# A change to a kernel

A Trainium2 kernel in raw Bass. Each change is traced through the code before it is run; then its result is given, and at the end why.

## The inputs

From the reference program:

~~~python
D_MODEL = 1024
BATCH = 1
SEQ = 256
DEPTH = 2
N_MIXERS = 4
RMS_EPS = 1e-6
D_FF = ((8 * D_MODEL // 3 + 255) // 256) * 256
DA_HEAD_DIM = 64
DA_HEADS = D_MODEL // (2 * DA_HEAD_DIM)
DA_QBLOCK = 128
RT_HEADS = 4
RT_KEY_DIM = D_MODEL // RT_HEADS
RT_VAL_DIM = 2 * RT_KEY_DIM
RT_CHUNK = 128
SG_WIDTH = 3 * D_MODEL
SG_GROUPS = 8
SG_CHUNK = 128
LRU_WIDTH = ((4 * D_MODEL // 3 + 255) // 256) * 256
LRU_BLOCK = 128
LRU_BLOCKS = LRU_WIDTH // LRU_BLOCK
CONV_WIDTH = 4
RG_C = 8.0
DEPTH_2 = 1
CHUNK = 64
N_PAST_CHUNKS = 8
BAND = (N_PAST_CHUNKS + 1) * CHUNK
ATT_HEADS = 8
ATT_HEAD_DIM = 64
ATT_WIDTH = ATT_HEADS * ATT_HEAD_DIM
MAX_REL = 256
N_REL = 2 * MAX_REL + 1
DN_HEADS = 4
DN_HEAD_DIM = 128
DN_WIDTH = DN_HEADS * DN_HEAD_DIM
CONV_K = 4
D_FF_2 = 4 * D_MODEL
EPS = 1e-6
SPLITS = [ATT_WIDTH, 2 * ATT_WIDTH, 3 * ATT_WIDTH,
          3 * ATT_WIDTH + 3 * DN_WIDTH,
          3 * ATT_WIDTH + 4 * DN_WIDTH,
          3 * ATT_WIDTH + 4 * DN_WIDTH + DN_HEADS]
def setup_inputs(seed=0):
    out = dict(first_inputs(seed))
    for name, value in second_inputs(seed + 1).items():
        if name != "x":
            out[name + "_2"] = value
    return out
def setup_inputs(seed=0):
    import zlib
    import numpy as np
    out = dict(_drawn_inputs(seed))
    spreads = {}
    factors = {'ffn1_norm': 2.981,
     'ffn2_norm': 4.856,
     'da_q_gain': 2.907,
     'da_k_gain': 2.851,
     'da_subln': 3.195,
     'rt_subln': 32.218,
     'att_q_gain_2': 3.797,
     'att_k_gain_2': 3.771,
     'att_out_gain_2': 21.867,
     'dn_out_gain_2': 32.512,
     'rel_bias_2': 7.787,
     'dn_a_log_2': 5.125,
     'ffn_norm_gain_2': 8.0}
    for name, (base, spread) in spreads.items():
        noise = np.random.default_rng([zlib.crc32(name.encode()), seed]).standard_normal(out[name].shape)
        drawn = base * np.exp(spread * noise) if base else spread * noise
        out[name] = __import__('jax').numpy.asarray(drawn.astype(out[name].dtype))
    for name, factor in factors.items():
        out[name] = (out[name] * factor).astype(out[name].dtype)
    return out
~~~

## The kernel

This version passes the check below. Parts that the changes do not touch are left out, as marked.

~~~python
from contextlib import ExitStack
import numpy as np
import concourse.bass as bass
from concourse import mybir
ALU = mybir.AluOpType
ACT = mybir.ActivationFunctionType
AX_X = mybir.AxisListType.X
F32 = mybir.dt.float32
F32R = mybir.dt.float32r
P = 128
T = 256
D = 1024
KD = D // P
EPS = 1e-6
RING = 3
BLOCK = 2048
FF = 2816
FFC = FF // 256
DA_H, DA_DH = 8, 64
LAM_INIT = 0.8 - 0.6 * float(np.exp(-0.3 * 0))
RT_H, RT_DK, RT_DV = 4, 256, 512
AT_H, AT_DH, N_REL, MAX_REL = 8, 64, 513, 256
CHUNK = 64
DN_H, DN_D, CONV_K = 4, 128, 4
# ... lines 25 to 28 left out
C_IDENT = 0
# ... lines 30 to 35 left out
def constants():
# ... lines 37 to 45 left out
    for n in range(LEVELS):
        half = 1 << n
# ... lines 48 to 60 left out
def first_then_second_block(nc, A, out):
    ctx = ExitStack()
    with ctx:
        def sb(name, shape, dt=F32):
            return ctx.enter_context(nc.sbuf_tensor(name, shape, dt))
        def sem(name):
            return ctx.enter_context(nc.semaphore(name))
        raw = sb("raw", [P, RING, BLOCK])
        w_hi = sb("w_hi", [P, RING, BLOCK], F32R)
        w_lo = sb("w_lo", [P, RING, BLOCK], F32R)
        x = sb("x", [P, 2, D])
# ... lines 72 to 78 stand in the diff
        hid = sb("hid", [P, 2, 512])
        square = hid[:, :, :].rearrange("p t n -> p (t n)")
        hT_hi = sb("hT_hi", [P, 4, T], F32R)
        hT_lo = sb("hT_lo", [P, 4, T], F32R)
        ident_r = hT_lo[:, 0, 0:P]
        diag_bias = hT_hi[:, :, :].rearrange("p a (b n) -> p (a b) n", b=2)
        table = sb("table", [P, C_END])
        room = sb("room", [P, 2 * 6144])
        rstd_row = room[:, 2 * 6144 - T:2 * 6144]
# ... lines 88 to 93 stand in the diff
        out_scale = sb("out_scale", [P, 2])
        neghalf = sb("neghalf", [P, 64])
        da_gain = sb("da_gain", [P, 2])
        lam_exp = sb("lam_exp", [P, 4])
# ... lines 98 to 113 left out
        da_proj, at = carve(0, 2, 3072)
        prob, at = carve(at, 2, 2, 384)
        prob1, at = carve(at, 384)
        mixed, at = carve(at, 2, 384)
        mixT, at = carve(at, 384)
        head_out, at = carve(at, 2, P)
        da_lam, at = carve(at, 4, DA_DH)
        lam_prod, at = carve(at, 2, DA_DH)
        subln, at = carve(at, P)
        rt_q, at = carve(0, 2, D)
        rt_k, at = carve(at, 2, D)
        rt_v, at = carve(at, 2, RT_H * RT_DV)
        rt_g, at = carve(at, 2, RT_H * RT_DV)
# ... lines 127 to 136 left out
        mx_dn, at = carve(0, 3, 2, 512)
        mx_gate, at = carve(at, 2, 512)
        mx_att, at = carve(at, 3, 2, 512)
        free = at
        conv_in, at = carve(at, 12, CONV_K - 1 + T)
        conv_v, at = carve(at, 4, T)
# ... lines 143 to 151 left out
        def flat(ap):
            return ap.rearrange("p a b -> p (a b)")
# ... lines 154 to 158 left out
        dn_XT = by_pair(flat(conv_v)[:, 0:512])
        dn_LT = by_pair(xg[:, 0, 0:512])
        dn_exprow = by_pair(xg[:, 1, :])
        dn_Y = by_pair(flat(dn_khT)[:, 0:512])
        dn_val = by_pair(room[:, free:free + 1024])
        dn_kcT = [by_pair(room[:, free + 2048 + c * 512:free + 2560 + c * 512]) for c in range(2)]
        dn_state, dn_vnew = [xg[:, 0, 0:512], flat(kT[:, 4:6, :])], xg[:, 0, 512:1024]
        dn_y = room[:, 0:1024].rearrange("p (t n) -> p t n", t=2)
        sq8 = by_pair(square)
# ... lines 168 to 176 stand in the diff
        att_gain = sb("att_gain", [P, 2])
        tail_w = sb("tail_w", [P, KD, 8])
        tail_hi = sb("tail_hi", [P, KD, 8], F32R)
# ... lines 180 to 189 left out
        bank = [ctx.enter_context(nc.psum_tensor(f"bank{i}", [P, 512], F32)) for i in range(8)]
        ident = table[:, C_IDENT:C_IDENT + P]
        raw_full = [sem(f"raw_full{s}") for s in range(RING)]
        hi_ready = sem("hi_ready")
# ... lines 194 to 208 stand in the diff
        ss_ready = sem("ss_ready")
        rstd_ready = sem("rstd_ready")
        pool_chain = sem("pool_chain")
# ... lines 212 to 228 left out
        qk_sumsq = sem("qk_sumsq")
# ... lines 230 to 336 left out
        first = {}
        total = 0
        PHASES = [("ffn0", FFN_BLOCKS), ("da_in", 12), ("da_out", 4), ("ffn1", FFN_BLOCKS),
                  ("ffn2", FFN_BLOCKS), ("rt_in", 24), ("rt_out", 8), ("ffn3", FFN_BLOCKS),
                  ("mix_in", 14), ("mix_out", 4), ("ff2", 4 * FF2C)]
        for name, blocks in PHASES:
            first[name] = total
# ... lines 344 to 359 stand in the diff
                    if a not in ("da_in", "rt_in", "mix_in")]
        level = [table[:, C_LEVEL + n * CHUNK:C_LEVEL + n * CHUNK + CHUNK].unsqueeze(1).to_broadcast([P, 8, CHUNK])
                 for n in range(LEVELS)]
# ... lines 363 to 374 left out
        def _(sp):
            def claim(n, turns):
                sp.wait_ge(lo_ready, n + 1 + RING * turns)
            def load_in_pair(n, w, j, c, turns=0):
                claim(n, turns)
                rows = w.rearrange("(j k p) n -> j p k n", k=4, p=P)[j]
                dst = raw[:, n % RING, :].rearrange("p (k h n) -> p k h n", k=4, h=2)
                for h in range(2):
                    sp.dma_start(dst[:, :, h, :], rows[:, :, bass.ds(c * 256 + h * FF, 256)])\
                        .then_inc(raw_full[n % RING], 16)
            def load_in(n, w, j, col, turns=0):
                claim(n, turns)
                rows = w.rearrange("(j k p) n -> j p k n", k=4, p=P)[j]
                dst = raw[:, n % RING, :].rearrange("p (k n) -> p k n", k=4)
                for h in range(2):
                    sp.dma_start(dst[:, 2 * h:2 * h + 2, :], rows[:, 2 * h:2 * h + 2, bass.ds(col, 512)])\
                        .then_inc(raw_full[n % RING], 16)
            def load_out(n, w, r, turns=0):
                claim(n, turns)
# ... lines 394 to 404 stand in the diff
                ks = slice(2 * kh, 2 * kh + 2)
                for h in range(2):
                    sp.dma_start(dst[:, ks, h, :], rows[:, ks, h * FF:h * FF + 256])\
                        .then_inc(raw_full[0] if kh else raw_half, 16)
            def ffn(f, n0, first_loaded=False):
# ... lines 410 to 412 left out
                with sp.Fori(0, FFC - 1) as i:
# ... lines 414 to 426 left out
            def ff2(n0):
# ... lines 428 to 441 left out
            def load_da():
                for s, name in enumerate(("da_q_gain", "da_k_gain")):
                    for m in range(2):
                        sp.dma_start(da_gain[m * DA_DH:(m + 1) * DA_DH, s:s + 1],
                                      A[name].rearrange("a d -> d a")).then_inc(da_small, 16)
                sp.dma_start(da_lam[:, :, :], A["da_lambda"][0].partition_broadcast(P)).then_inc(da_small, 16)
                sp.dma_start(subln[:, :], A["da_subln"][0].partition_broadcast(P)).then_inc(da_small, 16)
                sp.dma_start(bias[:, :, :].rearrange("p h n -> p (h n)"), A["c_alibi"]).then_inc(bias_full, 16)
            def load_mix():
                w = A["w_in_2"][0].rearrange("(k p) n -> p k n", p=P)
                sp.dma_start(tail_w[:, :, :], w[:, :, 3584:3592]).then_inc(mx_small, 16)
                for dst, src in ((a_log, A["dn_a_log_2"][0]), (dt_bias, A["dn_dt_bias_2"][0])):
                    sp.dma_start(dst[:, :], src.partition_broadcast(P)).then_inc(mx_small, 16)
                for s, name in enumerate(("att_q_gain_2", "att_k_gain_2")):
                    for m in range(2):
                        sp.dma_start(att_gain[m * AT_DH:(m + 1) * AT_DH, s:s + 1],
                                      A[name].rearrange("a d -> d a")).then_inc(mx_small, 16)
            for q in range(4):
                t, cols = q % 2, slice(q // 2 * 512, q // 2 * 512 + 512)
                sp.dma_start(piece(x, q), A["x"][0, t * P:t * P + P, cols]).then_inc(x_full[q], 16)
                if q == 1:
# ... lines 463 to 485 stand in the diff
            ff2(first["ff2"])
            sp.wait_ge(x_stored, 64)
        @block.scalar
        def _(act):
            def split(n, turns=0):
                act.wait_ge(raw_full[n % RING], 32 * (n // RING + 1) + 32 * turns)
                used(act, n - RING, turns)
                act.activation(w_hi[:, n % RING, :], raw[:, n % RING, :], ACT.Copy).then_inc(hi_ready, 1)
            def norm(g, n=None):
                def squares(t):
                    if g:
                        act.wait_ge(resid_done, 4 * (g - 1) + t + 3)
                    if 2 * g + t:
# ... lines 499 to 537 stand in the diff
                act.activation(dst, bank[at + b][:, T:2 * T], ACT.Copy).then_inc(cross_ready, 1)
            def ffn(f, n0):
                cb = FFC * f
                def silu(c, i=0, at=4):
                    for b in range(4):
# ... lines 543 to 550 left out
                        else:
                            dst = (relu, relu, hid)[b][:, 0, b % 2 * T:b % 2 * T + T]
                            cross_terms(b, at, 3 * (cb + c) + b + 1 + 3 * i, dst)
                def turn(c, i=0, at=0):
                    act.wait_ge(hid_ready, 2 * (cb + c + 1) + 2 * i)
                    if at == 0:
                        used(act, n0 + 1, i)
                    act.activation(flat(hT_hi[:, at:at + 2, :]), hid[:, 0, :], ACT.Copy).then_inc(ht_hi_ready, 1)
                def row():
                    act.wait_ge(row_psum, f + 1)
                    act.activation(rstd_row, bank[4][:, 0:T], ACT.Copy).then_inc(row_ready, 1)
# ... lines 562 to 580 left out
            def ff2(n0):
                def take(c, n_j1, i=0, turns=0, at=4):
                    for b in range(4):
                        dst = relu[:, b // 2, b % 2 * T:b % 2 * T + T]
# ... lines 585 to 591 left out
                def turn(c, n, b, i=0, turns=0):
                    act.wait_ge(hid_ready, 88 + 4 * c + 2 * b + 2 + 4 * i)
                    used(act, n + b, turns)
                    act.activation(flat(hT_hi[:, 2 * b:2 * b + 2, :]), relu[:, b, :], ACT.Copy).then_inc(ht_hi_ready, 1)
# ... lines 596 to 622 left out
            def da():
# ... lines 624 to 632 left out
                def turned_q(c):
                    act.wait_ge(qk_turned, 2 * c + 1)
                    act.activation(qT[:, 2 * c:2 * c + 2, :].rearrange("p h n -> p (h n)"), bank[(6, 0, 0, 2)[c]][:, :], ACT.Copy,
                                   scale=da_gain[:, 0:1]).then_inc(qT_ready, 1)
                def exponentials(i, m):
# ... lines 638 to 640 left out
                    for b in range(2):
                        cols = slice(0, P) if b == 0 else slice(P, 384)
                        act.activation(prob[:, i % 2, m, cols], bank[6 + m][:, cols], ACT.Exp,
                                       bias=neg_max[:, i % 2, 2 * m + b:2 * m + b + 1],
                                       accum_out=p_sum[:, i % 2, 2 * m + b:2 * m + b + 1])\
# ... lines 646 to 651 left out
                def out_squares(h):
                    act.wait_ge(o_psum, h + 1)
                    for t in range(2):
# ... lines 655 to 658 left out
                        act.activation(square[:, 0:P], bank[5][:, t * P:t * P + P], ACT.Square,
                                       accum_out=head_ss[:, t:t + 1]).then_inc(o_sumsq, 1)
# ... lines 661 to 717 left out
            def rt():
                n0, n1 = first["rt_in"], first["rt_out"]
                def turned_y(h):
                    dst, _, at = rt_yT[h]
                    for t in range(2):
                        act.wait_ge(yT_psum, 2 * h + t + 1)
                        act.activation(dst[:, at:at + 4, t * P:t * P + P], by_four(bank[(6 if h else 0) + t][:, :]),
                                       ACT.Copy).then_inc(yT_hi, 1)
# ... lines 726 to 732 stand in the diff
                    if m:
                        split(n0 + 2 * m + 2)
                    if m in (6, 7):
                        for c in range(2 * (m - 6), 2 * (m - 6) + 2):
                            act.wait_ge(qk_turned, 8 + 2 * c + 1)
                            act.activation(qT[:, 2 * c:2 * c + 2, :].rearrange("p h n -> p (h n)"), bank[6][:, :],
                                           ACT.Copy).then_inc(qT_ready, 1)
# ... lines 740 to 743 left out
                    if m >= 8:
                        h = m - 8
                        act.wait_ge(o_psum, 8 + h + 1)
                        for t in range(2):
# ... lines 748 to 750 left out
                            act.activation(square[:, t * 512:t * 512 + 512], bank[4 + t][:, :], ACT.Square,
                                           accum_out=head_ss[:, t:t + 1]).then_inc(o_sumsq, 1)
# ... lines 753 to 758 left out
            def mix():
# ... lines 760 to 772 left out
                def silu(s):
                    act.wait_ge(mx_conv, 12 * s + 12)
                    act.activation(flat(conv_out[s]), flat(conv_out[s]), ACT.Silu).then_inc(mx_silu, 1)
# ... lines 776 to 780 left out
                def squares(s):
                    if s:
                        act.wait_ge(mx_dnss, 1)
                    act.wait_ge(mx_tok, 2 * s + 2)
                    act.activation(flat(sq8), flat(dn_tok[s]), ACT.Square).then_inc(mx_dnsq, 1)
                def probabilities(i):
# ... lines 787 to 789 left out
                    for b in range(2):
                        cols = slice(0, P) if b == 0 else slice(P, 384)
# ... lines 792 to 794 left out
                def turned_probabilities(h):
# ... lines 796 to 798 left out
                    act.activation(probT, bank[2][:, 0:384], ACT.Copy).then_inc(mx_PT, 1)
                def turned_output(p, b):
                    for t in range(2):
                        act.wait_ge(yT_psum, 8 + 2 * p + t + 1)
                        act.activation(xT_hi[:, 4 * p:4 * p + 4, t * P:t * P + P], by_four(bank[b + t][:, :]), ACT.Copy)\
                            .then_inc(yT_hi, 1)
                act.wait_ge(rt_decayed, 2 * RT_H)
# ... lines 806 to 812 stand in the diff
                act.dma_start(dn_gain, A["dn_out_gain_2"][0].partition_broadcast(P)).then_inc(mx_small, 16)
                act.dma_start(out_gain, A["att_out_gain_2"][0].partition_broadcast(P)).then_inc(mx_small, 16)
                dst = [mx_dn[:, m, :, :] for m in range(3)] + [mx_att[:, m, :, :] for m in range(3)] + [mx_gate]
                def read(m):
                    read_chunk(n0, 18, m, dst[m], ACT.Silu if m == 6 else ACT.Copy, mx_pair[m])
                for m in range(3):
# ... lines 819 to 821 left out
                    if m == 0:
                        act.wait_ge(mx_small, MX_SMALL)
                        act.activation(tail_hi[:, :, :], tail_w[:, :, :], ACT.Copy).then_inc(mx_tail_hi, 1)
                    read(m)
                act.wait_ge(mx_tail, 1)
                act.activation(tail_row, bank[6][0:8, 0:T], ACT.Copy).then_inc(mx_tail_sb, 1)
# ... lines 828 to 833 left out
                act.activation(conv_w[:, :], bank[7][:, 0:48], ACT.Copy).then_inc(mx_convw, 1)
                act.wait_ge(mx_convw, 1)
                act.wait_ge(mx_abs, 1)
                act.activation(ez, uu, ACT.Exp, scale=-1.0).then_inc(mx_exp, 1)
# ... lines 838 to 886 left out
                for n in range(1, LEVELS):
                    act.wait_ge(mx_Y, n)
                    act.activation(flat(dn_Y), bank[4][:, :], ACT.Copy).then_inc(mx_Ysb, 1)
# ... lines 890 to 895 left out
                for b in (1, 0):
                    if b == 0:
                        act.wait_ge(mx_vnew, 1)
                    act.activation(flat(quarter(dn_val, b)), bank[4 + b][:, :], ACT.Copy).then_inc(mx_valsb, 1)
# ... lines 900 to 908 left out
                act.activation(square[:, 0:512], bank[4][:, :], ACT.Square).then_inc(mx_osq, 1)
                turned_output(0, 0)
                act.wait_ge(mx_O, 4)
                act.activation(square[:, 512:1024], bank[5][:, :], ACT.Square).then_inc(mx_osq, 1)
                turned_output(1, 6)
                split(n1 + 3)
# ... lines 915 to 938 stand in the diff
                act.dma_start(out[0].rearrange("(t p) d -> p t d", p=P)[:, q % 2, q // 2 * 512:q // 2 * 512 + 512],
                              piece(x, q)).then_inc(x_stored, 16)
        @block.gpsimd
        def _(pool):
# ... lines 943 to 947 left out
            def norm(g):
                pool.wait_ge(ss_ready, 2 * (g + 1))
                link(pool.tensor_scalar(meansq[:, :], sumsq[:, :], 1.0 / D, EPS, ALU.mult, ALU.add))
                pool.tensor_tensor(rstd[:, :], meansq[:, :], neghalf[:, 0:2], ALU.pow).then_inc(rstd_ready, 1)
                if g in (0, 2, 3, 5):
                    pool.wait_ge(rstd_ready, g + 1)
                    pool.tensor_scalar(out_scale[:, :], rstd[:, :], 0.5, None, ALU.mult).then_inc(scale_ready, 1)
                elif g == 7:
                    pool.wait_ge(rstd_ready, g + 1)
                    pool.tensor_tensor(out_scale[:, :], rstd[:, :], rstd[:, :], ALU.mult).then_inc(scale_ready, 1)
            def split(n):
                pool.wait_ge(lo_ready, RING + n)
                pool.wait_ge(hi_ready, n + 1)
                pool.tensor_tensor(w_lo[:, n % RING, :], raw[:, n % RING, :], w_hi[:, n % RING, :].bitcast(F32),
                                   ALU.subtract).then_inc(lo_ready, 1)
# ... lines 963 to 1081 left out
        def _(dve):
# ... lines 1083 to 1091 left out
            def split(n, turns=0):
                dve.wait_ge(hi_ready, n + 1 + RING * turns)
                dve.tensor_tensor(w_lo[:, n % RING, :], raw[:, n % RING, :], w_hi[:, n % RING, :].bitcast(F32),
                                  ALU.subtract).then_inc(lo_ready, 1)
            def ff2(n0):
                def square_relu(c, i=0, at=4):
                    done = 4 * (44 + c) + 4 * i
# ... lines 1099 to 1104 left out
                def turn(c, b, i=0):
                    dve.wait_ge(ht_hi_ready, 44 + 2 * c + b + 1 + 2 * i)
                    dve.tensor_tensor(flat(hT_lo[:, 2 * b:2 * b + 2, :]), relu[:, b, :],
                                      flat(hT_hi[:, 2 * b:2 * b + 2, :]).bitcast(F32), ALU.subtract)\
                        .then_inc(ht_lo_ready, 1)
# ... lines 1110 to 1124 left out
                for b in range(2):
                    turn(FF2C - 1, b)
            def residual(phase, q, scale):
                if q < 3:
                    dve.wait_ge(acc_done, 3 * phase + q + 1)
                else:
                    used(dve, last_out[phase])
                if scale is None and q == 0:
                    dve.wait_ge(scale_ready, SCALES[phase])
                factor = out_scale[:, q % 2:q % 2 + 1] if scale is None else scale
                dve.scalar_tensor_tensor(piece(x, q), bank[q][:, :], factor, piece(x, q), ALU.mult, ALU.add)\
# ... lines 1136 to 1192 stand in the diff
            def ffn(f, n0):
                cb = FFC * f
                def hidden(c, i=0, at=4):
                    done = 4 * (cb + c) + 4 * i
                    cols = [slice(0, T), slice(T, 2 * T)]
                    for b in range(2):
                        whole(relu[:, 1, cols[b]], at, b, relu[:, 0, cols[b]], done + b + 1)
                    if at == 0:
                        dve.wait_ge(row_ready, f + 1)
                    dve.wait_ge(in_taken, done + 2)
# ... lines 1203 to 1205 left out
                    for b in range(2):
# ... lines 1207 to 1209 left out
                        dve.wait_ge(in_taken, done + b + 3)
                        dve.tensor_tensor(hid[:, 0, cols[b]], hid[:, 1, cols[b]], relu[:, 0, cols[b]], ALU.mult)\
                            .then_inc(hid_ready, 1)
                def turn(c, i=0, at=0):
                    dve.wait_ge(ht_hi_ready, cb + c + 1 + i)
                    dve.tensor_tensor(flat(hT_lo[:, at:at + 2, :]), hid[:, 0, :],
                                      flat(hT_hi[:, at:at + 2, :]).bitcast(F32), ALU.subtract).then_inc(ht_lo_ready, 1)
# ... lines 1217 to 1232 left out
            def da():
# ... lines 1234 to 1252 left out
                def mix_maps(h):
# ... lines 1254 to 1258 left out
                    for b in range(2):
                        cols = slice(0, P) if b == 0 else slice(P, 384)
# ... lines 1261 to 1264 left out
                    for b in range(2):
                        cols = slice(0, P) if b == 0 else slice(P, 384)
# ... lines 1267 to 1384 left out
            def mix():
# ... lines 1386 to 1605 left out
                for t in range(2):
                    dve.tensor_tensor(by_four(dn_y[:, t, :]), by_four(bank[4 + t][:, :]), wide(dn_rstd[:, 0, 4 * t:4 * t + 4]),
# ... lines 1608 to 1611 left out
                split(n1 + 3)
                split(n1 + 4)
            dve.sem_inc(lo_ready, RING)
# ... lines 1615 to 1629 stand in the diff
        @block.tensor
        def _(pe):
            def split_product(dst, lT_hi, lT_lo, r_hi, r_lo, start, stop):
                pe.matmul(dst, lT_hi, r_hi, start=start, stop=False)
                pe.matmul(dst, lT_hi, r_lo, start=False, stop=False)
# ... lines 1635 to 1656 stand in the diff
                        mm.then_inc(done, 1)
                mm.then_inc(wt_used, 1)
            def out_block(n, lhs, k0, start, stop, turns=0, norm=None, accs=range(4)):
                wait_block(n, turns)
                hi = w_hi[:, n % RING, :].rearrange("p (k n) -> p k n", k=2)
                lo = w_lo[:, n % RING, :].rearrange("p (k n) -> p k n", k=2)
                for q in accs:
                    if q == 3 and norm is not None:
                        turn(norm, 0)
                    tok = slice(q % 2 * P, q % 2 * P + P)
                    cols = slice(q // 2 * 512, q // 2 * 512 + 512)
                    for k in range(2):
                        mm = split_product(bank[q][:, :], lhs[0][:, k0 + k, tok], lhs[1][:, k0 + k, tok],
                                           hi[:, k, cols], lo[:, k, cols], start and k == 0, stop and k == 1)
                    if stop and q < 3:
                        mm.then_inc(acc_done, 1)
                    elif q == 3:
                        mm.then_inc(wt_used, 1)
# ... lines 1675 to 1712 stand in the diff
                    if j == 1 and b < 3:
                        mm.then_inc(in_done, 1)
                    if row is not None and b == 1:
                        pe.wait_ge(rstd_ready, norm + 1)
                        for t in range(2):
                            tr = pe.matmul(bank[4][:, t * P:t * P + P], rstd[:, t:t + 1].to_broadcast([P, P]), ident,
                                           start=t == 0, stop=t == 1)
                        tr.then_inc(row_psum, 1)
# ... lines 1721 to 1728 stand in the diff
                        pe.wait_ge(lo_half, 1)
                    for b in range(4):
                        cols = slice(b * P, b * P + P)
                        for k in (2 * kh, 2 * kh + 1):
                            pe.matmul(bank[b][:, :], hi[:, k, cols], flat(xT[:, k, :, :]), start=k == 0, stop=False)
                            mm = pe.matmul(bank[b][:, T:2 * T], lo[:, k, cols], xT_hi[:, k, :], start=False, stop=False)
# ... lines 1735 to 1755 left out
            def ff2(n0):
# ... lines 1757 to 1787 left out
            def da():
                n0 = first["da_in"]
                both = ident_r.unsqueeze(1).to_broadcast([P, 2, P])
                def out_part(h, q):
# ... lines 1792 to 1798 left out
                    cols = slice(h % 2 * D + q // 2 * 512, h % 2 * D + q // 2 * 512 + 512)
                    tok = slice(q % 2 * P, q % 2 * P + P)
# ... lines 1801 to 1806 left out
                def half_block(u, t):
# ... lines 1808 to 1815 left out
                    hi, lo = by_four(w_hi[:, n % RING, :]), by_four(w_lo[:, n % RING, :])
                    tok = slice(t * P, t * P + P)
# ... lines 1818 to 1989 left out
            def mix():
# ... lines 1991 to 2150 left out
                for s in range(2):
                    pe.wait_ge(mx_dnn, s + 1)
                    for t in range(2):
                        for h in range(4):
                            tr = pe.transpose(bank[4 + s * 2 + t][:, h * P:h * P + P], dn_tok[s][:, 4 * t + h, :], ident)
# ... lines 2156 to 2161 left out
                for b, rhs in ((4, dn_khT), (7, dn_qhT)):
                    for u in range(8):
                        for r in halves:
                            tok = slice(u // 4 * P + r.start, u // 4 * P + r.stop)
# ... lines 2166 to 2221 left out
                out_block(n1 + 1, (xT_hi, xT_lo), 2, False, False, accs=(1, 2, 3))
                pe.wait_ge(yT_lo, 8 + 4)
                out_block(n1 + 2, (xT_hi, xT_lo), 4, False, False)
                out_block(n1 + 3, (xT_hi, xT_lo), 6, False, True, norm=7)
            pe.sem_inc(wt_used, RING)
            def keep_busy(count):
                for _ in range(count):
                    pe.matmul(bank[0][0:64, 0:64], neghalf[:, :], neghalf[:, :], start=True, stop=True)
# ... lines 2230 to 2239 stand in the diff
            ffn(2, first["ffn2"])
            rt()
            ffn(3, first["ffn3"])
            mix()
            ff2(first["ff2"])
USED = ["x", "ffn1_norm", "ffn1_w_in", "ffn1_w_out", "mix_norm", "ffn2_norm", "ffn2_w_in", "ffn2_w_out",
        "da_w_in", "da_q_gain", "da_k_gain", "da_lambda", "da_subln", "da_w_out", "rt_w_in", "rt_subln",
        "rt_w_out", "mix_norm_gain_2", "w_in_2", "att_q_gain_2", "att_k_gain_2", "rel_bias_2",
        "att_out_gain_2", "dn_conv_w_2", "dn_a_log_2", "dn_dt_bias_2", "dn_out_gain_2", "w_out_2",
        "ffn_norm_gain_2", "w_ff1_2", "w_ff2_2"]
def program(nc, shapes):
    A = {}
    for name, (shape, dtype) in shapes.items():
        A[name] = nc.dram_tensor(f"in_{name}", shape, dtype, kind="ExternalInput").ap()
# ... lines 2254 to 2263 left out
~~~

## The check

Each version is built for the chip and then run in the instruction-level simulator with its race detector on. The run must end, and the outputs must be finite and agree with the reference within bounds. A version can fail by a data race, a semaphore race, a deadlock, NaN or inf, wrong values, a read of memory that it has not written, or a refusal by the build. The simulator fills memory that was never written with NaN and refuses most reads of bytes that still belong to an earlier tile. The race detector takes semaphore waits and drains, with what follows from them, as order. Queue order serves between TensorE's matmuls and transposes, except in the row-tile case below; on another engine it does not order a compute instruction's write after an earlier compute instruction's read, whatever the distance. It also counts as data races, when nothing orders them, two engines on one PSUM bank and 32-partition quadrant, reads included; two matmuls from different row tiles of one tiling mode into one bank and quadrant; and two Pool instructions in which different Q7 cores both read or both write the same 16 partitions, the cores being counted from each operand's start partition. A wait on an engine's compute instruction covers its earlier compute instructions. Most reads of SBUF or PSUM bytes last written under another tensor's name are refused, padding included.

## Change 1, to the kernel above

~~~diff
--- before.py
+++ after.py
@@ -72,7 +72,7 @@
         xg = sb("xg", [P, 2, D])
         xT = sb("xT", [P, KD, 2, T], F32R)
         xT_hi, xT_lo = xT[:, :, 0, :], xT[:, :, 1, :]
-        gains = sb("gains", [P, 2, D])
+        late = sb("late", [P, 768])
         with nc.sbuf_tensor("relu", [P, 2, 512], F32) as relu:
             pass
         off_bias = sb("off_bias", [P, 8, P], F32R)
@@ -88,6 +88,7 @@
         qT = sb("qT", [P, 8, T])
         kT = sb("kT", [P, 8, T])
         bias = sb("bias", [P, 8, T])
+        gain_cols = sb("gain_cols", [P, 64])
         sumsq = sb("sumsq", [P, 2])
         meansq = sb("meansq", [P, 2])
         rstd = sb("rstd", [P, 2])
@@ -168,9 +169,10 @@
         dn_MT = [by_pair(square[:, 0:512]), by_pair(square[:, 512:1024])]
         halves = [slice(0, CHUNK), slice(CHUNK, P)]
         att_y = mx_att[:, 0, :, :]
-        out_gain = gains[:, 0, 0:512]
-        conv_row = gains[0:CONV_K * 12, 0, 512:640]
-        dn_gain = gains[:, 0, 640:768]
+        out_gain = late[:, 0:512]
+        conv_row = late[0:CONV_K * 12, 512:640]
+        dn_gain = late[:, 640:768]
+        gain_rows = late[0:64, 0:P]
         conv_w = sb("conv_w", [P, CONV_K * 12])
         a_log = sb("a_log", [P, DN_H])
         dt_bias = sb("dt_bias", [P, DN_H])
@@ -194,15 +196,15 @@
         lo_ready = sem("lo_ready")
         wt_used = sem("wt_used")
         x_full = [sem(f"x_full{q}") for q in range(4)]
-        gain0_full = [sem("gain0_full0"), sem("gain0_full1")]
         raw_half = sem("raw_half")
         hi_half = sem("hi_half")
         lo_half = sem("lo_half")
         table_full = sem("table_full")
         gain_full = [sem("gain_full0"), sem("gain_full1")]
+        gain_psum = sem("gain_psum")
+        gain_ready = sem("gain_ready")
         acc_done = sem("acc_done")
         resid_done = sem("resid_done")
-        xg_ready = sem("xg_ready")
         xt_psum = sem("xt_psum")
         xt_hi_ready = sem("xt_hi_ready")
         xt_lo_ready = sem("xt_lo_ready")
@@ -344,16 +346,16 @@
             total += blocks
         ffn_weights = [(A["ffn1_w_in"][0], A["ffn1_w_out"][0]), (A["ffn2_w_in"][0], A["ffn2_w_out"][0]),
                        (A["ffn1_w_in"][1], A["ffn1_w_out"][1]), (A["ffn2_w_in"][1], A["ffn2_w_out"][1])]
-        norm_gains = [A["ffn1_norm"][0], A["mix_norm"][0], A["ffn2_norm"][0], A["ffn1_norm"][1],
-                      A["mix_norm"][1], A["ffn2_norm"][1], A["mix_norm_gain_2"][0],
-                      A["ffn_norm_gain_2"][0]]
+        GAIN_ROW = {0: 0, 3: 8, 1: 16, 4: 24, 2: 32, 5: 40, 6: 48, 7: 56}
         NORM_OF = {"ffn0": 0, "da_in": 1, "ffn1": 2, "ffn2": 3, "rt_in": 4, "ffn3": 5, "mix_in": 6, "ff2": 7}
         PROJ_NORM = {0: 1, 6: 4, 18: 6}
         SCALES = {0: 1, 2: 2, 3: 3, 5: 4, 7: 5}
         def piece(tensor, q):
             return tensor[:, q % 2, (q // 2) * 512:(q // 2) * 512 + 512]
-        def turned(tensor, q):
-            return tensor[:, 4 * (q // 2):4 * (q // 2) + 4, (q % 2) * P:(q % 2) * P + P]
+        def gain_of(g, k):
+            return gain_cols[:, GAIN_ROW[g] + k:GAIN_ROW[g] + k + 1]
+        def turned_x(k):
+            return bank[4 + k // 4 * 2 + k % 2][:, k % 4 // 2 * T:k % 4 // 2 * T + T]
         def by_four(ap):
             return ap.rearrange("p (k n) -> p k n", k=4)
         last_out = [first[a] + b - 1 for a, b in PHASES
@@ -394,11 +396,6 @@
                 for h in range(2):
                     sp.dma_start(raw[:, n % RING, h * D:(h + 1) * D], w[bass.ds(r * 256 + h * P, P), :])\
                         .then_inc(raw_full[n % RING], 16)
-            def load_gain(g):
-                if g >= 2:
-                    sp.wait_ge(xg_ready, 4 * (g - 1))
-                sp.dma_start(gains[:, g % 2, :], norm_gains[g].partition_broadcast(P))\
-                    .then_inc(gain_full[g % 2], 16)
             def load_first_half(kh):
                 rows = ffn_weights[0][0].rearrange("(j k p) n -> j p k n", k=4, p=P)[0]
                 dst = raw[:, 0, :].rearrange("p (k h n) -> p k h n", k=4, h=2)
@@ -463,23 +460,16 @@
                     load_first_half(0)
             load_first_half(1)
             ffn(0, first["ffn0"], first_loaded=True)
-            load_gain(1)
             load_da()
-            load_gain(2)
             for u in range(12):
                 load_in(first["da_in"] + u, A["da_w_in"][0], u % 2, da_cols[u // 2])
             out_blocks(first["da_out"], A["da_w_out"][0], 4)
-            load_gain(3)
             ffn(1, first["ffn1"])
-            load_gain(4)
             ffn(2, first["ffn2"])
             load_mix()
-            load_gain(5)
             project(first["rt_in"], A["rt_w_in"][0], 12)
             out_blocks(first["rt_out"], A["rt_w_out"][0], 8)
-            load_gain(6)
             ffn(3, first["ffn3"])
-            load_gain(7)
             for u in range(14):
                 load_in(first["mix_in"] + u, A["w_in_2"][0], u % 2, (1536, 2048, 2560, 0, 512, 1024, 3072)[u // 2])
             out_blocks(first["mix_out"], A["w_out_2"][0], 4)
@@ -499,39 +489,34 @@
                         act.wait_ge(ss_ready, 2 * g + t)
                     act.activation(square[:, :], x[:, t, :], ACT.Square, accum_out=sumsq[:, t:t + 1])\
                         .then_inc(ss_ready, 1)
-                def split_first():
-                    for kh, (full, count, done) in enumerate(((raw_half, 32, hi_half), (raw_full[0], 32, hi_ready))):
-                        act.wait_ge(full, count)
-                        at = slice(kh * 1024, kh * 1024 + 1024)
-                        act.activation(w_hi[:, 0, at], raw[:, 0, at], ACT.Copy).then_inc(done, 1)
-                for q in range(4):
-                    act.wait_ge(xt_psum, 4 * g + q + 1)
-                    act.activation(turned(xT_hi, q), by_four(bank[4 + q][:, :]), ACT.Copy)\
-                        .then_inc(xt_hi_ready, 1)
-                    if q >= 2 and g:
-                        squares(q - 2)
-                    if q == 2 and g:
-                        split(n + 2)
-                    if q == 1 and not g:
-                        split_first()
+                def split_half(n, kh):
+                    act.wait_ge(raw_full[n] if n or kh else raw_half, 32)
+                    at = slice(kh * 1024, kh * 1024 + 1024)
+                    act.activation(w_hi[:, n, at], raw[:, n, at], ACT.Copy).then_inc(hi_ready if kh else hi_half, 1)
+                def hi(half):
+                    for k in range(4 * half, 4 * half + 4):
+                        act.wait_ge(xt_psum, 8 * g + k + 1)
+                        if k % 4 >= 2:
+                            act.wait_ge(xt_lo_ready, 8 * g + k - 1)
+                        act.activation(xT_hi[:, k, :], turned_x(k), ACT.Copy, scale=gain_of(g, k)).then_inc(xt_hi_ready, 1)
                 if g == 0:
-                    split(1)
+                    act.wait_ge(gain_ready, 1)
+                    hi(0)
+                    split_half(0, 0)
+                    hi(1)
+                    split_half(0, 1)
+                    split_half(1, 0)
+                    split_half(1, 1)
                     for q in range(4):
                         act.wait_ge(x_full[q], 16)
                     squares(0)
                     squares(1)
-            def norm_whole(g, n):
-                def squares(t):
-                    act.wait_ge(resid_done, 4 * (g - 1) + t + 3)
-                    act.wait_ge(ss_ready, 2 * g + t)
-                    act.activation(square[:, :], x[:, t, :], ACT.Square, accum_out=sumsq[:, t:t + 1])\
-                        .then_inc(ss_ready, 1)
-                for q in range(4):
-                    act.wait_ge(xt_psum, 4 * g + q + 1)
-                    act.activation(turned(xT_hi, q), by_four(bank[4 + q][:, :]), ACT.Copy)\
-                        .then_inc(xt_hi_ready, 1)
-                    if q in (1, 2):
-                        squares(q - 1)
+                    return
+                act.wait_ge(gain_ready, 2)
+                hi(0)
+                squares(0)
+                squares(1)
+                hi(1)
                 split(n + 2)
             def cross_terms(b, at, ready, dst):
                 act.wait_ge(in_done, ready)
@@ -726,7 +711,7 @@
                 act.wait_ge(scores_ready, 2 * DA_H)
                 act.dma_start(bias[:, 0:RT_H, :].rearrange("p h n -> p (h n)"), A["c_decay"]).then_inc(rt_small, 16)
                 norm(4, n0)
-                act.wait_ge(xt_psum, 4 * 5)
+                act.wait_ge(qk_sumsq, 8)
                 act.dma_start(xg[:, :, :], A["rt_subln"][0].rearrange("(a h) v -> a (h v)", a=2).partition_broadcast(P))\
                     .then_inc(rt_small, 16)
                 for m in range(12):
@@ -806,7 +791,8 @@
                 act.dma_start(bias[:, :, :], bass.AP(A["rel_bias_2"].tensor, MAX_REL - (P - 1), [[1, P], [N_REL, AT_H], [1, T]]))\
                     .then_inc(mx_bias, 16)
                 norm(6, n0)
-                act.wait_ge(xg_ready, 28)
+                act.wait_ge(gain_psum, 2)
+                act.wait_ge(resid_done, 24)
                 act.dma_start(flip, A["c_flip"]).then_inc(mx_small, 16)
                 act.dma_start(conv_row, A["dn_conv_w_2"][0].rearrange("j (c p) -> (j c) p", p=P))\
                     .then_inc(mx_small, 16)
@@ -915,24 +901,27 @@
                 split(n1 + 4)
                 split(n1 + 5)
             act.sem_inc(proj_read, 6)
-            act.dma_start(gains[:, 0, 0:512], norm_gains[0][0:512].partition_broadcast(P)).then_inc(gain0_full[0], 16)
+            by_row = lambda ap: ap.rearrange("l (k p) -> (l k) p", p=P)
             act.dma_start(ident, A["c_table"][:, C_IDENT:C_IDENT + P]).then_inc(table_full, 16)
-            act.dma_start(gains[:, 0, 512:D], norm_gains[0][512:D].partition_broadcast(P)).then_inc(gain0_full[1], 16)
+            for at, name, part in ((0, "ffn1_norm", 0), (16, "mix_norm", 0), (32, "ffn2_norm", 1),
+                                   (48, "mix_norm_gain_2", 1), (56, "ffn_norm_gain_2", 1)):
+                rows = by_row(A[name])
+                act.dma_start(gain_rows[at:at + rows.shape[0], :], rows).then_inc(gain_full[part], 16)
             act.wait_ge(pool_chain, 1)
             act.activation(lam[:, :], neghalf[:, 0:1], ACT.Silu)
             norm(0)
             act.dma_start(table[:, P:], A["c_table"][:, P:]).then_inc(table_full, 16)
             ffn(0, first["ffn0"])
             da()
-            norm_whole(2, first["ffn1"])
+            norm(2, first["ffn1"])
             ffn(1, first["ffn1"])
-            norm_whole(3, first["ffn2"])
+            norm(3, first["ffn2"])
             ffn(2, first["ffn2"])
             rt()
-            norm_whole(5, first["ffn3"])
+            norm(5, first["ffn3"])
             ffn(3, first["ffn3"])
             mix()
-            norm_whole(7, first["ff2"])
+            norm(7, first["ff2"])
             ff2(first["ff2"])
             for q in range(4):
                 act.wait_ge(resid_done, 4 * (len(last_out) - 1) + q + 1)
@@ -1136,57 +1125,36 @@
                     .then_inc(resid_done, 1)
                 dve.wait_ge(resid_done, 4 * phase + q + 1)
             def norm(g, scale=None, n=None):
-                def lo(q):
-                    dve.wait_ge(xt_hi_ready, 4 * g + q + 1)
-                    dve.tensor_tensor(turned(xT_lo, q), by_four(bank[4 + q][:, :]), turned(xT_hi, q).bitcast(F32),
-                                      ALU.subtract).then_inc(xt_lo_ready, 1)
-                if g:
-                    dve.wait_ge(gain_full[g % 2], 16 * ((g + 1) // 2))
-                for q in range(4):
-                    if g:
-                        residual(g - 1, q, scale)
-                    else:
-                        dve.wait_ge(x_full[q], 16)
-                        dve.wait_ge(gain0_full[q // 2], 16)
-                    gain = gains[:, g % 2, q // 2 * 512:q // 2 * 512 + 512]
-                    dve.tensor_tensor(piece(xg, q), piece(x, q), gain, ALU.mult)\
-                        .then_inc(xg_ready, 1)
-                    if q >= 1 and g:
-                        lo(q - 1)
-                    if q == 2 and g:
-                        split(n)
-                if g:
-                    lo(3)
-                else:
-                    for q in range(4):
-                        lo(q)
-                        if q == 1:
-                            for kh, (ready, done) in enumerate(((hi_half, lo_half), (hi_ready, lo_ready))):
-                                dve.wait_ge(ready, 1)
-                                at = slice(kh * 1024, kh * 1024 + 1024)
-                                dve.tensor_tensor(w_lo[:, 0, at], raw[:, 0, at], w_hi[:, 0, at].bitcast(F32),
-                                                  ALU.subtract).then_inc(done, 1)
-                        if q == 3:
-                            split(1)
-            def norm_whole(g, scale, n):
-                def gained(q):
-                    residual(g - 1, q, scale)
-                    gain = gains[:, g % 2, q // 2 * 512:q // 2 * 512 + 512]
-                    dve.tensor_tensor(piece(xg, q), piece(x, q), gain, ALU.mult).then_inc(xg_ready, 1)
-                def lo(q):
-                    dve.wait_ge(xt_hi_ready, 4 * g + q + 1)
-                    dve.tensor_tensor(turned(xT_lo, q), by_four(bank[4 + q][:, :]), turned(xT_hi, q).bitcast(F32),
-                                      ALU.subtract).then_inc(xt_lo_ready, 1)
-                dve.wait_ge(gain_full[g % 2], 16 * ((g + 1) // 2))
-                gained(0)
-                gained(1)
+                def lo(half):
+                    for k in range(4 * half, 4 * half + 4):
+                        dve.wait_ge(xt_hi_ready, 8 * g + k + 1)
+                        dve.scalar_tensor_tensor(xT_lo[:, k, :], turned_x(k), gain_of(g, k), xT_hi[:, k, :].bitcast(F32),
+                                                 ALU.mult, ALU.subtract).then_inc(xt_lo_ready, 1)
+                def split_half(n, kh):
+                    dve.wait_ge(hi_ready if kh else hi_half, n + 1)
+                    at = slice(kh * 1024, kh * 1024 + 1024)
+                    dve.tensor_tensor(w_lo[:, n, at], raw[:, n, at], w_hi[:, n, at].bitcast(F32), ALU.subtract)\
+                        .then_inc(lo_ready if kh else lo_half, 1)
+                if g == 0:
+                    for part in range(2):
+                        dve.wait_ge(gain_psum, part + 1)
+                        cols = slice(32 * part, 32 * part + 32)
+                        dve.tensor_copy(gain_cols[:, cols], bank[3][:, cols]).then_inc(gain_ready, 1)
+                    dve.wait_ge(gain_ready, 2)
+                    lo(0)
+                    split_half(0, 0)
+                    lo(1)
+                    split_half(0, 1)
+                    split_half(1, 0)
+                    split_half(1, 1)
+                    return
+                residual(g - 1, 0, scale)
+                residual(g - 1, 1, scale)
+                residual(g - 1, 2, scale)
                 lo(0)
-                gained(2)
+                residual(g - 1, 3, scale)
+                split(n)
                 lo(1)
-                gained(3)
-                lo(2)
-                split(n)
-                lo(3)
             def whole(dst, at, b, cross, count):
                 dve.wait_ge(cross_ready, count)
                 dve.tensor_tensor(dst, bank[at + b][:, 0:T], cross, ALU.add).then_inc(in_taken, 1)
@@ -1615,15 +1583,15 @@
             norm(0)
             ffn(0, first["ffn0"])
             da()
-            norm_whole(2, 1.0, first["ffn1"] + 1)
+            norm(2, 1.0, first["ffn1"] + 1)
             ffn(1, first["ffn1"])
-            norm_whole(3, None, first["ffn2"] + 1)
+            norm(3, None, first["ffn2"] + 1)
             ffn(2, first["ffn2"])
             rt()
-            norm_whole(5, 1.0, first["ffn3"] + 1)
+            norm(5, 1.0, first["ffn3"] + 1)
             ffn(3, first["ffn3"])
             mix()
-            norm_whole(7, 1.0, first["ff2"] + 1)
+            norm(7, 1.0, first["ff2"] + 1)
             ff2(first["ff2"])
             for q in range(4):
                 residual(len(last_out) - 1, q, None)
@@ -1635,22 +1603,26 @@
                 return pe.matmul(dst, lT_lo, r_hi, start=False, stop=stop)
             def wait_block(n, turns):
                 pe.wait_ge(lo_ready, n + 1 + RING + RING * turns)
-            def turn(g, q):
-                pe.wait_ge(xg_ready, 4 * g + q + 1)
-                for k in range(4):
-                    at = (q // 2) * 512 + k * P
-                    tr = pe.transpose(bank[4 + q][:, k * P:k * P + P], xg[:, q % 2, at:at + P], ident)
-                tr.then_inc(xt_psum, 1)
+            def turn(g, half):
+                for q in (2 * half, 2 * half + 1):
+                    if g:
+                        pe.wait_ge(resid_done, 4 * (g - 1) + q + 1)
+                    else:
+                        pe.wait_ge(x_full[q], 16)
+                for k in range(4 * half, 4 * half + 4):
+                    for t in range(2):
+                        tr = pe.transpose(turned_x(k)[:, t * P:t * P + P], x[:, t, k * P:k * P + P], ident)
+                    tr.then_inc(xt_psum, 1)
             def in_block(n, j, banks, turns=0, norm=None, done=None):
                 wait_block(n, turns)
                 hi, lo = by_four(w_hi[:, n % RING, :]), by_four(w_lo[:, n % RING, :])
                 for t in range(2):
-                    if norm is not None:
-                        if norm and 2 * j + t < 3:
-                            turn(norm, 2 * j + t + 1)
-                        pe.wait_ge(xt_lo_ready, 4 * norm + 2 * j + t + 1)
+                    if norm is not None and j == 0 and t == 1:
+                        turn(norm, 1)
                     tok = slice(t * P, t * P + P)
                     for k in range(4):
+                        if norm is not None and t == 0:
+                            pe.wait_ge(xt_lo_ready, 8 * norm + 4 * j + k + 1)
                         mm = split_product(bank[banks + t][:, :], xT_hi[:, 4 * j + k, tok], xT_lo[:, 4 * j + k, tok],
                                            hi[:, k, :], lo[:, k, :], j == 0 and k == 0, j == 1 and k == 3)
                     if j == 1 and t == 0:
@@ -1675,38 +1647,24 @@
             def whole_block(n, j, at, turns=0, norm=None, free=None, row=None):
                 wait_block(n, turns)
                 hi, lo = by_four(w_hi[:, n % RING, :]), by_four(w_lo[:, n % RING, :])
-                def products(b, tok=None):
+                def products(b):
                     cols, dst = slice(b * P, b * P + P), bank[at + b]
-                    half = slice(0, T) if tok is None else slice(tok * P, tok * P + P)
-                    if tok is None:
-                        out, cross = dst[:, :], dst[:, T:2 * T]
-                    else:
-                        out = dst[:, :].rearrange("p (s n) -> p s n", s=2)[:, :, half]
-                        cross = dst[:, T + half.start:T + half.stop]
                     def upper(k):
-                        mov = flat(xT[:, 4 * j + k, :, :]) if tok is None else xT[:, 4 * j + k, :, half]
-                        return pe.matmul(out, hi[:, k, cols], mov, start=j == 0 and k == 0 and not tok,
+                        if norm is not None and b == 0:
+                            pe.wait_ge(xt_lo_ready, 8 * norm + 4 * j + k + 1)
+                        return pe.matmul(dst[:, :], hi[:, k, cols], flat(xT[:, 4 * j + k, :, :]), start=j == 0 and k == 0,
                                          stop=j == 1 and k == 3)
                     def lower(k):
-                        return pe.matmul(cross, lo[:, k, cols], xT_hi[:, 4 * j + k, half], start=False, stop=False)
+                        if norm is not None and b == 0 and j:
+                            pe.wait_ge(xt_lo_ready, 8 * norm + 4 * j + k + 1)
+                        return pe.matmul(dst[:, T:2 * T], lo[:, k, cols], xT_hi[:, 4 * j + k, :], start=False, stop=False)
                     for part in ((upper, lower) if j == 0 else (lower, upper)):
                         for k in range(4):
                             mm = part(k)
                     return mm
-                blocks = range(4)
-                if norm and j == 0:
-                    turn(norm, 1)
-                    for t in range(2):
-                        pe.wait_ge(xt_lo_ready, 4 * norm + t + 1)
-                        for b in range(2):
-                            products(b, t)
-                            if b == 0:
-                                turn(norm, 2 + t)
-                    blocks = range(2, 4)
-                    pe.wait_ge(resid_done, 4 * norm)
-                elif norm is not None:
-                    pe.wait_ge(xt_lo_ready, 4 * norm + 2 * j + 2)
-                for b in blocks:
+                for b in range(4):
+                    if norm is not None and j == 0 and b == 2:
+                        turn(norm, 1)
                     if free is not None and j == 0:
                         pe.wait_ge(in_taken, free + b + 1)
                     mm = products(b)
@@ -1721,8 +1679,9 @@
                 mm.then_inc(wt_used, 1)
             def first_block():
                 hi, lo = by_four(w_hi[:, 0, :]), by_four(w_lo[:, 0, :])
-                pe.wait_ge(xt_lo_ready, 2)
+                pe.wait_ge(gain_ready, 2)
                 for kh in range(2):
+                    pe.wait_ge(xt_lo_ready, 2 * kh + 2)
                     if kh:
                         wait_block(0, 0)
                     else:
@@ -2230,10 +2189,12 @@
             pe.wait_ge(pool_chain, 1)
             keep_busy(14)
             pe.wait_ge(table_full, 16)
-            for q in range(4):
-                turn(0, q)
-                if q % 2:
-                    keep_busy(5)
+            for part in range(2):
+                pe.wait_ge(gain_full[part], (32, 48)[part])
+                rows = slice(32 * part, 32 * part + 32)
+                pe.transpose(bank[3][:, rows], gain_rows[rows, :], ident[rows, rows]).then_inc(gain_psum, 1)
+                turn(0, part)
+                keep_busy((8, 3)[part])
             ffn(0, first["ffn0"])
             da()
             ffn(1, first["ffn1"])
~~~

### Trace

1. Hunks, in order.
- `gains` gives way to `late` [128,768]; `gain_cols` [128,64] is new; `out_gain`, `conv_row`, `dn_gain`, `gain_rows` are views of `late`.
- Semaphores: `gain0_full`, `xg_ready` go; `gain_psum`, `gain_ready` come.
- `GAIN_ROW`, `gain_of`, `turned_x(k)` (banks 4 to 7).
- SP: `load_gain` removed, with its `xg_ready` waits.
- ACT `norm`: eight scaled copies per norm, `split_half`; `norm_whole` removed.
- ACT `rt`, `mix`: new waits before DMAs into `xg` and `late`.
- ACT start: five gain DMAs on `gain_full`.
- DVE `norm`: `lo`, `split_half`, copies out of bank 3.
- PE: `turn` transposes `x` itself; `in_block`, `whole_block`, `first_block` wait on counts of 8 per norm.
- PE start: two gain transposes into bank 3.

2. Layout and counts. `turned_x(k)` for k = 0..7 gives banks 4,5,4,5,6,7,6,7 at columns 0,0,256,256,0,0,256,256. `ffn1_norm`, `mix_norm` and `ffn2_norm` have 2 layers, so 16 rows each at rows 0, 16, 32. The last two have 8 rows each at 48 and 56. `GAIN_ROW` matches: g=3 gives 8, g=4 gives 24, g=5 gives 40. `gain_full[0]` gets two DMAs (32) and `gain_full[1]` three (48), equal to `(32, 48)[part]`. All 64 rows are written before the transposes read them. SBUF use shrinks by about 5 KiB per partition.

3. The gain transposes. `pe.transpose(bank[3][:, rows], gain_rows[rows, :], ident[rows, rows])`. Part 0 takes operands from partitions 0..31 and writes bank 3, columns 0..31, partitions 0..127. Part 1 takes operands from partitions 32..63 and writes columns 32..63 of the same bank, again all 128 partitions. Both have K=32 and M=128, so they share one tiling mode. The Trainium skill, TensorE: Matmul & The Clock Gate, states that the row tile follows the operands' start partition, so these are row tiles 0 and 32. Is anything besides queue order between them? PE's waits between them are `x_full[0]`, `x_full[1]` and `gain_full[1]`. All three count DMA completions and none follows from a PE instruction. The instructions in between (`turn(0, 0)`, `keep_busy(8)`) carry no wait on `gain_psum`. The check denies queue order across row tiles and counts two such matmuls into one bank and quadrant as a race. The pair is unordered on every schedule.

4. Bank 3, PE against DVE. DVE runs `wait_ge(gain_psum, 1)`, then `tensor_copy(gain_cols[:, 0:32], bank[3][:, 0:32])` with an increment of `gain_ready`. PE's part 1 transpose writes bank 3 on the same quadrants. Does PE wait on `gain_ready` first? Its only such wait is `pe.wait_ge(gain_ready, 2)` in `first_block`, which comes after. Does the DVE copy wait for part 1? It waits for `gain_psum` 1 only. The Trainium skill, PSUM — Partial Sum Buffer, states that disjoint columns of one bank and quadrant still collide between two engines. This is a second unordered pair: a DVE read against a PE write on bank 3.

5. Banks 4 and 5, PE against ACT, g=0. `turn(0, 0)` increments `xt_psum` after each k. ACT's `hi(0)` at k=0 waits `xt_psum >= 1` and reads `bank[4][:, 0:256]`. PE's k=2 transposes write `bank[4][:, 256:512]`, with no wait inside the k loop. ACT's read at k=0 waits for count 1, while k=2 gives count 3. PE waits for neither `xt_hi_ready` nor `xt_lo_ready` before k=2. The same holds for k=1 against k=3 on bank 5, for k=4/6 on bank 6 and k=5/7 on bank 7. It repeats at every norm; g=4 waits 33 for k=0 and g=7 waits 57. DVE's `lo` at k=0 follows `xt_hi_ready >= 8g+1` and so also lacks order against the k=2 write. The old code signalled once per whole bank, and that guard is gone. A third bank conflict, certain by construction.

6. Banks 4 to 7, ACT against DVE. ACT at k=2 waits `xt_lo_ready >= 8g+1`, DVE's k=0 read of bank 4. At k=3 it waits 8g+2, at k=6 8g+5, at k=7 8g+6. DVE at k waits `xt_hi_ready >= 8g+k+1`. Reads of each bank alternate under waits, so this pair closes. No cycle arises for g=0: DVE's `lo(0)` needs `gain_ready` 2, hence `gain_psum` 2, which PE gives after waiting on DMAs and `pool_chain` 1 alone.

7. `gain_cols` readers. ACT at g=0 waits `gain_ready >= 1` and uses columns 0..7, written by part 0. Later norms wait for 2. DVE waits for 2 before `lo(0)`. These reads close. The `scalar_tensor_tensor` has one PSUM input, one SBUF input and an SBUF pointer scalar, all from partition 0, which is legal.

8. `split_half(1, 0)`. ACT waits `raw_full[1] >= 32` and increments `hi_half` to 2. DVE waits `hi_half >= 2`, then `hi_ready >= 2` for (1,1). `hi_ready` gains 2 over the norm, as before (one from `split_first`, one from `split(1)`). `lo_ready` goes 3, 4, 5, as before. `lo_half` reaches 2; PE waits for 1, met by DVE's first increment. Slot 1 of `w_hi` is unused before, so dropping `used` costs nothing here.

9. Deadlock in later norms. ACT runs `hi(0)`, `squares(0)` (`resid_done >= 4(g-1)+3`), `squares(1)` (`+4`), `hi(1)`. DVE runs residual 0..2, `lo(0)`, residual 3. `lo(0)` needs `hi(0)`, which needs `turn(g, 0)`, issued before the q=3 products of the last output block after `resid_done` +1 and +2; those need `acc_done` from q=0,1, already issued. Residual 3 needs `wt_used` from q=3, issued after `turn` with no further wait. `turn(norm, 1)` at b==2 waits for +3 and +4, which are reachable. DVE's `split(n)` sits before `lo(1)` and needs ACT's split of block n0+1. That split stands in lines left out, so it is not traced. ACT's `split(n+2)` follows `hi(1)`. No printed cycle.

10. `first_block`. kh=0 waits `xt_lo_ready >= 2` for k=0,1 and kh=1 waits 4 for k=2,3. Its writes to bank 3 follow `gain_ready >= 2`, so they are ordered after both DVE copies.

11. Late DMAs. `mix` overwrites `late` after `gain_psum >= 2`, which covers both transposes' reads of `gain_rows`. `flip` and the earlier readers of `xg` before the `rt_subln` DMA are in lines left out; `qk_sumsq >= 8` cannot be checked.

12. Weighing. The Trainium skill does not say that a 32-row transpose starting at partition 32 is refused, and its operands start at matching partitions, so the build is expected to accept it. Three PSUM conflicts stand in the opening microseconds, none depending on schedule: bank 3 DVE read against the part 1 transpose (step 4), the two row tiles into bank 3 (step 3), and the ACT read of bank 4 against the k=2 transposes (step 5). All are of one kind, and whichever is met first gives the same report. The forecast is a data race on a PSUM bank during norm 0.

Verdict before the run: it fails with a data race (chance of passing: 3 in 100).

### Result

The version failed with a data race.

~~~text
PsumBankConflict: PSUM bank conflict (core 0): Activation READ(bank4) and the earlier PE WRITE(bank4) both use PSUM bank 4, partitions 0-31, and nothing orders them: the earlier instruction is PE instruction #21 and engine Activation is only synchronized with PE instructions through #17.
Prior Instruction I-4212 :  PE Matmult out=[dt.float32@bank4_set+384:[[512, 128], [1, 128]]] in=[dt.float32@table_set:[[896, 128], [1, 128]], dt.float32@x_set+1280:[[2048, 128], [1, 128]]] start_tensor_calc=True stop_tensor_calc=True is_transpose=True tile_size=(128, 128) tile_position=(0, 0)  update:S[xt_psum]++1
Current Instruction I-805 : ACT Activation wait:S[xt_psum]>=1 out=[dt.float32r@xT_set:[[4096, 128], [1, 256]]] in=[dt.float32@bank4_set:[[512, 128], [1, 256]], 0, dt.float32@gain_cols_set:[[64, 128], [1, 1]], 0] func=ActivationFunctionType.Copy  update:S[xt_hi_ready]++1
~~~

## Trying a fix

Step 5 found this: ACT's `xt_psum >= 1` copy reads bank 4 against PE #21, writing bank4+384. Each copy must wait for both transposes of its bank. Steps 3 and 4 name bank 3's two further races; PE waiting on `gain_ready` before part 1 closes both.

~~~diff
--- before.py
+++ after.py
@@ -496,5 +496,5 @@
                 def hi(half):
                     for k in range(4 * half, 4 * half + 4):
-                        act.wait_ge(xt_psum, 8 * g + k + 1)
+                        act.wait_ge(xt_psum, 8 * g + (k | 2) + 1)
                         if k % 4 >= 2:
                             act.wait_ge(xt_lo_ready, 8 * g + k - 1)
@@ -2192,4 +2192,6 @@
             for part in range(2):
                 pe.wait_ge(gain_full[part], (32, 48)[part])
+                if part:
+                    pe.wait_ge(gain_ready, 1)
                 rows = slice(32 * part, 32 * part + 32)
                 pe.transpose(bank[3][:, rows], gain_rows[rows, :], ident[rows, rows]).then_inc(gain_psum, 1)
~~~

The copies of k=0 and k=1 now wait for counts 3 and 4, so each bank is complete before ACT reads it, and DVE follows ACT. Bank 3 runs transpose, copy, transpose. No cycle arises, since `turn` holds no wait between its k and the first DVE copy needs only part 0. The risk lies in left-out lines: the reuse of `xg` after `qk_sumsq`, and output blocks that may still read `xT` when the wider copies overwrite it. Chance of passing: 66 in 100.

The patched version passed the check.

The run confirms that the build and race detector accept both hunks together; neither was tested alone, and the patched version was not run on a chip. It cures the fault. "both transposes of its bank" is loose: a bank takes four transposes, two per chunk. Given up: early copies of k=0, 1, 4 and 5, and part 1's overlap with the first `gain_cols` copy; a second bank could serve part 1. The forecast's risks guessed at left-out lines.

## Why change 1 failed

The check judges a PSUM pair of two engines by bank and quadrant, not by column. The Trainium skill, PSUM — Partial Sum Buffer, agrees that disjoint columns collide: the chip raises `PSUM_COLLISION`, and colliding reads mostly return wrong data when the accesses overlap. The check also refuses two matmuls from different row tiles of one tiling mode into one bank and quadrant without order. Before the change, `turn` signalled once per whole bank, and no gain transposes existed. After it, `xt_psum` rises after each k, so count 1 lets ACT read bank 4 while the k=2 transposes may still write it.

The trace in hindsight. Step 5 decided it: it named the reported pair. One sentence of step 5 is false for g=0. DVE's `lo` at k=0 is ordered after the k=2 write there, because it follows the wait for `gain_ready` 2, hence `gain_psum` 2, and PE gives that count after all of `turn(0, 0)`. The sentence holds for the later norms.

Step 12 calls the three conflicts one kind, but step 3's pair is two TensorE writes from different row tiles, a rule of its own. The result settles step 12's doubt: the build accepted the transpose from partition 32.

The bank 3 faults of steps 3 and 4 were not reported. The patched version orders both pairs; whether each alone fails the check is not run. Steps 9 and 11 rested on left-out lines and said so; step 8's remark that slot 1 of `w_hi` is unused earlier also rests on them. The patched version passes with those left-out lines unchanged.

To carry over. When a change packs several TensorE outputs into one PSUM bank and signals more finely, list the bank of each index. Check, for every TensorE write to that bank and quadrant and not only for the columns read, that the reader's waits cover it or that the write itself waits for the reader.
